# A change to a kernel

A Trainium2 kernel in raw Bass. Each change is traced through the code before it is run; then its result is given, and at the end why.

## The inputs

From the reference program:

~~~python
D_MODEL = 1024
BATCH = 1
SEQ = 512
DEPTH = 1
N_Q_HEADS = 16
N_KV_HEADS = 2
HEAD_DIM = 64
Q_PER_KV = N_Q_HEADS // N_KV_HEADS
WINDOW = 128
BLOCK = 128
ROPE_THETA = 500000.0
ROPE_DIM = HEAD_DIM // 4
ATTN_W = N_Q_HEADS * HEAD_DIM
KV_W = N_KV_HEADS * HEAD_DIM
CONV_CH = D_MODEL
CONV_WIDTH = 31
D_FF = 2816
PLE_DIM = 256
EPS = 1e-6
NEG_INF = -1e30
SPLIT_SIZES = (ATTN_W, KV_W, KV_W, 2 * CONV_CH, 2 * D_MODEL)
D_IN = sum(SPLIT_SIZES)
CHUNK = 64
MIX_WIDTH = D_MODEL
POOL_WIDTH = MIX_WIDTH // 2
POOL_WINDOWS = (2, 4, 8, 16)
POOL_GROUPS = len(POOL_WINDOWS)
POOL_GROUP_DIM = POOL_WIDTH // POOL_GROUPS
DN_WIDTH = MIX_WIDTH - POOL_WIDTH
DN_HEADS = 4
DN_HEAD_DIM = DN_WIDTH // DN_HEADS
CONV_K = 4
IN_COLS = POOL_WIDTH + 4 * DN_WIDTH + 2 * DN_HEADS
MEM_LEN = 256
XA_HEADS = 4
XA_HEAD_DIM = D_MODEL // XA_HEADS
D_FF_2 = 4 * D_MODEL
_drawn_inputs = setup_inputs
def setup_inputs(seed=0):
    out = dict(first_inputs(seed))
    for name, value in second_inputs(seed + 1).items():
        if name != "x":
            out[name + "_2"] = value
    return out
def setup_inputs(seed=0):
    import zlib
    import numpy as np
    out = dict(_drawn_inputs(seed))
    spreads = {}
    factors = {'q_norm': 8.0,
     'k_norm': 8.0,
     'sinks': 8.0,
     'dw_b': 4.417,
     'conv_ln_g': 2.899,
     'conv_ln_b': 8.0,
     'ffn2_norm': 2.922,
     'ple_gate_norm': 5.893,
     'a_log_2': 3.201,
     'dt_bias_2': 8.0,
     'dn_out_norm_g_2': 4.824,
     'norm_xattn_g_2': 8.0,
     'mem_norm_g_2': 8.0,
     'norm_mlp_g_2': 7.014}
    for name, (base, spread) in spreads.items():
        noise = np.random.default_rng([zlib.crc32(name.encode()), seed]).standard_normal(out[name].shape)
        drawn = base * np.exp(spread * noise) if base else spread * noise
        out[name] = __import__('jax').numpy.asarray(drawn.astype(out[name].dtype))
    for name, factor in factors.items():
        out[name] = (out[name] * factor).astype(out[name].dtype)
    return out
~~~

## The kernel

This version passes the check below. Parts that the changes do not touch are left out, as marked.

~~~python
import numpy as np
T, D = 512, 1024
EPS = 1e-6
NHEAD, NKV = 16, 2
DFF, DFF2, MEM = 2816, 4096, 256
DNH = 4
NEG = -1e30
def gain_layout():
    out, at = {}, 0
    for name, n in (("ffn1_norm", 8), ("mix_norm", 8), ("q_norm", 1), ("k_norm", 1), ("sinks", 16),
                    ("dw_w", 248), ("dw_b", 8), ("conv_ln_g", 8), ("conv_ln_b", 8), ("ffn2_norm", 8),
                    ("ple_norm", 8), ("ple_gate_norm", 8), ("norm_mix_g_2", 8), ("pool_scale_2", 4),
# ... lines 13 to 17 left out
def shape_constants():
# ... lines 19 to 46 left out
    c2 = np.zeros((128, 1088), np.float32)
    j, i = np.arange(128)[:, None], np.arange(128)[None, :]
    c2[:, 0:128] = j <= i
    for lv in range(7):
# ... lines 51 to 68 left out
    def tick(self, kind, *names, by=1):
        kind = f"{self.tag}_{kind}"
        self.count[kind] = self.count.get(kind, 0) + by
        for name in names:
            assert name not in self.book.new, name
            self.book.new[name] = kind, self.count[kind]
        return self.sem(kind), by
    def wait_ge(self, *name):
        if self.book.known is None:
            return
        kind, value = self.book.known[name]
        if self.met.get(kind, 0) < value:
            self.met[kind] = value
            self.e.wait_ge(self.sem(kind), value)
def build(nc, io, book, plan):
# ... lines 84 to 88 left out
    MUL, ADD, SUB = ALU.mult, ALU.add, ALU.subtract
    GL, GN = gain_layout()
    ctx = ExitStack()
    with ctx:
# ... lines 93 to 95 left out
        def at(name, off, shape, dt=F32):
            n = 2 if dt == BF16 else 4
            for s in shape[1:]:
                n *= s
            assert base + off + n <= limit, (name, base + off + n - limit)
            return nc.alloc_sbuf_tensor_at(name, shape, dt, offset=base + off)
# ... lines 102 to 109 left out
        RAWS, WS = 3, 3
# ... lines 111 to 115 left out
        scr = [glob(f"scr{i}", [128, T]) for i in range(6)]
# ... lines 117 to 121 left out
        CB = cursor[0]
# ... lines 123 to 125 left out
        c2 = at("c2", CB, [128, 1088])
        PB = CB + 5376
        ident, ones, epsc = cg[:, 0:128], cg[:, 128:256], cg[:, 256:257]
        perm, ropeC, ropeS = c1[:, 0:128], c1[:, 128:640], c1[:, 640:1152]
        inclT = c2[:, 0:128]
# ... lines 131 to 152 left out
        ph, pl = at("ph", PB + 71424, [128, 2, T], F32R), at("pl", PB + 75520, [128, 2, T], F32R)
        eb = at("eb", PB + 79616, [128, 8, T])
        H2h, H2l = at("H2h", PB + 32768, [128, 8, T], F32R), at("H2l", PB + 49152, [128, 8, T], F32R)
        off = [PB]
        def ph2(name, shape, dt=F32):
            n = 4
            for s_ in shape[1:]:
                n *= s_
            off[0] += n
# ... lines 162 to 167 stand in the diff
        TT = ph2("TT", [128, 4, 4, 128])
        o_Xm = off[0]
        Xm = ph2("Xm", [128, 4, 4, 128])
        vb = ph2("vb", [128, 4, 4, 128])
        aT = ph2("aT", [128, 4, 4, 128])
        rows = ph2("rows", [128, 2, T])
        o_up = off[0]
# ... lines 175 to 184 stand in the diff
        vm = ph2("vm", [128, 2, D])
        qx = ph2("qx", [128, 8, T])
        mem = at("mem", off[0], [128, 8, MEM])
# ... lines 188 to 191 left out
        def cols(name, n):
            if name not in small_at:
                small_at[name] = small_next[0]
                small_next[0] += n
                assert small_next[0] <= 512
            return small[:, small_at[name]:small_at[name] + n]
        def gcol(name, j=0, n=1):
            a = GL[name][0] + j
            return gains[:, a:a + n]
# ... lines 201 to 216 left out
        def ps(key):
            return banks[bank_of[key]]
# ... lines 219 to 231 left out
        def tensor_program(pe):
# ... lines 233 to 242 left out
            def piece(name, row, nk, cols, width=128):
# ... lines 244 to 247 left out
                lo = wlo[i % WS][:, :].rearrange("p (k c) -> p k c", c=width)
                return i, h, lo
            def gemm(key, name, row, nk, cols, xh, xl, xn, k0=0, n=T, part=None, pin=False):
# ... lines 251 to 254 left out
                while k < nk:
                    m = min(8, nk - k)
                    i, h, lo = piece(name, row + k, m, cols)
                    pe.wait_ge("whi", i)
                    for kk in range(m):
                        at_ = k0 + k + kk
                        pe.wait_ge("hi", xn, at_)
                        pe.wait_ge("lo", xn, at_)
# ... lines 263 to 300 left out
            pe.wait_ge("ld", "cg")
# ... lines 302 to 315 left out
            pe.wait_ge("ld", "c1")
# ... lines 317 to 352 left out
            def scores(i):
                n, kv, pr = groups[i]
                lo = 128 if n == 0 else 0
# ... lines 356 to 442 left out
            def conv4(i):
                gemm(("cv", i), "w_in_2", 0, 8, [(512 + 128 * i, 128)], Hh, Hl, "mix2")
            def other(what, i):
                gemm((what, i), "w_in_2", 0, 8, [({"pi": 0, "zg": 2048}[what] + 128 * i, 128)], Hh, Hl, "mix2")
            def qk_columns(*tiles):
                for i in tiles:
                    pe.wait_ge("qk_sq", i)
                    columns(("qk", i), scr[3 + i % 3], ps(("cols", "k" if i >= 4 else "q")), 4, 4 * (i % 4))
            conv4(4)
            norm_columns("mix2")
            conv4(5)
            norm_R("mix2")
            conv4(6)
            conv4(7)
# ... lines 457 to 470 stand in the diff
            pe.wait_ge("drow")
            for b in range(4):
                sl = slice(128 * b, 128 * b + 128)
                e.matmul(bt2[:, 4 * b:4 * b + 4], brow[:, sl], cg[0:4, 0:4], start=True, stop=True)
                e.matmul(bt[:, 4 * b:4 * b + 4], grow[:, sl], cg[32:36, 32:36], start=True, stop=True)
                ins = e.matmul(bt[:, 16 + 4 * b:20 + 4 * b], drow[:, sl], cg[32:36, 32:36], start=True, stop=True)
            ins.then_inc(*pe.tick("sums", ("bt",)))
# ... lines 478 to 483 left out
            def chunk(h):
                bg = take(("bg", h))
                e.matmul(bg[:, :], cg[32:36, 32 + h:33 + h].to_broadcast([4, 128]), grow, start=True, stop=True).then_inc(*pe.tick("rows", ("bg", h)))
                bb = take(("bb", h))
                e.matmul(bb[:, :], cg[0:4, h:h + 1].to_broadcast([4, 128]), brow, start=True, stop=True).then_inc(*pe.tick("rows", ("bb", h)))
                kk, kq = take(("kk", h)), take(("kq", h))
                pe.wait_ge("qk", 4 + h)
                for blk in range(4):
                    sl, sq = slice(128 * blk, 128 * blk + 128), slice(4 + 128 * blk, 132 + 128 * blk)
                    ins = e.matmul(kk[:, sl], qkv[:, 4 + h, sq], qkv[:, 4 + h, sq], start=True, stop=True)
                ins.then_inc(*pe.tick("kk", ("kk", h)))
                pe.wait_ge("qk", h)
                for blk in range(4):
                    sl, sq = slice(128 * blk, 128 * blk + 128), slice(4 + 128 * blk, 132 + 128 * blk)
                    ins = e.matmul(kq[:, sl], qkv[:, 4 + h, sq], qkv[:, h, sq], start=True, stop=True)
                ins.then_inc(*pe.tick("kk", ("kq", h)))
# ... lines 500 to 503 left out
            chunk(0)
            conv4(8)
            chunk(1)
            conv4(9)
            chunk(2)
            chunk(3)
            conv4(10)
            def turned(key, h, src):
                b = take(key)
# ... lines 513 to 520 stand in the diff
                    for blk in range(4):
# ... lines 522 to 528 stand in the diff
                        ins = e.matmul(c_[:, 128 * blk:128 * blk + 128], Xm[:, h, blk, :], TT[:, h, blk, :], start=True, stop=True)
                    ins.then_inc(*pe.tick("inv", ("itt", lv, h)))
            def turn_T(lv):
                for h in range(4):
                    pe.wait_ge("TT", lv, h)
                    turned(("tt", lv, h), h, lambda blk: TT[:, h, blk, :])
            turn_T(0)
            conv4(11)
            level(1)
            turn_T(1)
            other("zg", 0)
            level(2)
# ... lines 541 to 559 stand in the diff
                pe.wait_ge("whi", i_p)
                pe.wait_ge("hi", "pool", g)
                pe.wait_ge("lo", "pool", g)
                e.matmul(b[:, :], wp_h[:, g, :], Hh[:, g, :], start=True, stop=False)
                e.matmul(b[:, :], wp_h[:, g, :], Hl[:, g, :], start=False, stop=False)
# ... lines 565 to 570 stand in the diff
                pe.wait_ge("vb", h)
                for blk in range(4):
                    ins = e.matmul(b[:, 128 * blk:128 * blk + 128], TT[:, h, blk, :], vb[:, h, blk, :], start=True, stop=True)
                ins.then_inc(*pe.tick("uw", ("u", h)))
                pe.wait_ge("kbg", h)
                for blk in range(4):
                    ins = e.matmul(c_[:, 128 * blk:128 * blk + 128], kbg[:, h, blk, :], TT[:, h, blk, :], start=True, stop=True)
# ... lines 578 to 588 left out
            for c in range(4):
                cur, v_ = St[c % 2], vn[c % 2]
                new = lambda h: u_[:, h, 0, :] if c == 0 else v_[:, h, :]
                if c:
                    b = take(("wS", c))
                    pe.wait_ge("wT", 3)
                    pe.wait_ge("St", c)
                    for h in range(4):
                        ins = e.matmul(b[:, 128 * h:128 * h + 128], wT[:, h, c, :], cur[:, h, :], start=True, stop=True)
                    ins.then_inc(*pe.tick("rule", ("wS", c)))
                    on_columns(c - 1)
                    if c >= 2:
# ... lines 601 to 608 stand in the diff
                    pe.wait_ge("kdec", 3)
                    for h in range(4):
                        ins = e.matmul(b[:, 128 * h:128 * h + 128], kdec[:, h, c, :], new(h), start=True, stop=True)
                    ins.then_inc(*pe.tick("rule", ("kv", c)))
                if c == 0:
                    pool_out(2)
                    pool_out(3)
                o = take(("o", c))
                for h in range(4):
                    oo = o[:, 128 * h:128 * h + 128]
                    pe.wait_ge("qg", h)
                    pe.wait_ge("aT", h)
# ... lines 621 to 639 left out
            def v_x(half, between):
                two = [take(("xv", half, 0)), take(("xv", half, 1))]
                for m in range(4):
                    if m in between:
                        between[m]()
                    i, h, lo = piece("w_xv_2", 2 * m, 2, [(512 * half, 512)], 512)
# ... lines 646 to 672 left out
            def pv_x(h):
                pe.wait_ge("vm", h // 2)
                pe.wait_ge("PX", h, 1)
                for kk in range(2):
# ... lines 677 to 679 left out
                    ins.then_inc(*pe.tick("pv", ("xpv", 2 * h + kk)))
# ... lines 681 to 715 left out
        def sync_program(sp):
            e = sp.e
            before = {}
            def load(key, dst, src):
                e.dma_start(dst, src).then_inc(*sp.tick(f"ld_{key}", ("ld", key), by=16))
            def weights(upto):
                for i in range(before.get("at", 0), min(upto, len(plan))):
# ... lines 723 to 730 left out
                    if is_early(i):
                        sp.wait_ge("kept", i)
                        sp.wait_ge("piece", i - WS)
                        e.dma_start(wlo[i % WS][:, 0:n].bitcast(F32), early_at(i)).then_inc(*sp.tick(f"lo{i % WS}", ("wlo", i), by=16))
# ... lines 735 to 773 left out
        def scalar_program(act):
# ... lines 775 to 784 left out
            def after(key):
                weights(ends[key] + 2)
# ... lines 787 to 793 left out
            def high(dst, src, xn, k, *more):
                e.copy(dst, src).then_inc(*act.tick("hi", ("hi", xn, k), *more))
# ... lines 796 to 885 left out
            for tile in range(9):
                after(("rope", tile))
                rope(tile)
                if tile == 0:
# ... lines 890 to 892 left out
                    for b in range(4):
                        for par in range(2):
                            ins = e.activation(vp[:, b, :, par, 64 * par:64 * par + 64],
                                               ps("vt")[:, 128 * b:128 * b + 128].rearrange("p (h d) -> p h d", h=2), AF.Copy,
                                               scale=cols(("r", "mix"), 4)[:, b:b + 1])
# ... lines 898 to 900 left out
            def soft(i):
                n, kv, pr = groups[i]
                lo = 128 if n == 0 else 0
# ... lines 904 to 909 left out
                for u in range(2):
                    for par in range(2):
                        h = 2 * u + par
                        b = ps(("sc", i, par))
                        ins = e.activation(P4[:, h, lo:256], b[:, 256 * u + lo:256 * u + 256], AF.Exp, bias=nm[:, h:h + 1],
                                           scale=fac[:, h:h + 1], accum_out=sm[:, h:h + 1])
# ... lines 916 to 924 left out
            def turn(i):
# ... lines 926 to 928 left out
                for kb in range(1 if n == 0 else 0, 2):
                    act.wait_ge("tr", i, kb)
                    e.copy(PT[:, kb, :, 2 * pr:2 * pr + 2, :], ps(("tr", i, kb))[:, :].rearrange("p (h a c) -> p h a c", h=2, a=2)).then_inc(
                        *act.tick("pt", ("pt", i, kb), ("free", ("tr", i, kb))))
            def pv(i):
# ... lines 934 to 937 left out
                e.copy(aoh[:, j:j + 2, 128 * n:128 * n + 128], ps(("pv", i))[:, 0:256].rearrange("p (j c) -> p j c", j=2)).then_inc(*act.tick("hi", *names))
# ... lines 939 to 962 left out
            def ln_silu(j):
                act.wait_ge("ln", j)
                e.activation(upad[:, j, 32:544], upad[:, j, 32:544], AF.Silu, bias=gcol("conv_ln_b", j), scale=gcol("conv_ln_g", j)).then_inc(*act.tick("silu", ("c", j)))
# ... lines 966 to 973 left out
            for j in range(8):
                after(("ap", j))
                if j == 1:
                    act.wait_ge("cols", "ln")
                    e.activation(cols("mu", 4), ps(("cols", "ln"))[:, 0:4], AF.Copy, scale=1.0 / D).then_inc(*act.tick("sd", ("mu",), ("free", ("cols", "ln"))))
# ... lines 979 to 991 left out
            for j in range(8):
                after(("cp", j))
                act.wait_ge("m", j)
                act.wait_ge("lo", "c", 7)
                high(moh[:, j, :], scr[j % 3][:, :], "mo", j)
            for j in range(8):
                after(("wo", j))
                if j == 4:
                    act.wait_ge("ld", "p")
# ... lines 1001 to 1054 left out
            def conv4(i):
                s = scr[i % 3][:, :] if i < 8 else vb[:, i - 8, :, :].rearrange("p b c -> p (b c)")
                act.wait_ge("cv_c", i)
                e.activation(qkv[:, i, 4:516], s, AF.Silu).then_inc(*act.tick("silu", ("cv", i)))
            def qk_square(i):
                act.wait_ge("cv", i)
                if i in (4, 6):
                    act.wait_ge("sum", "mix2", 7)
                elif i != 5:
                    act.wait_ge("cols", ("qk", {7: 4, 0: 6, 1: 7, 2: 5, 3: 0}[i]))
                e.activation(scr[3 + i % 3][:, :], qkv[:, i, 4:516], AF.Square).then_inc(*act.tick("sq", ("qk_sq", i)))
            def qk_deviation(key, last):
                act.wait_ge("cols", ("qk", last))
                e.activation(cols(("sd", key), 16), ps(("cols", key))[:, 0:16], AF.Sqrt, bias=epsc, scale=1.0).then_inc(
                    *act.tick("sd", ("sd", key), ("free", ("cols", key))))
            after(("cv", 5))
            deviation("mix2", 4, 1.0 / D)
            norm_R("mix2", "gate")
# ... lines 1073 to 1081 stand in the diff
            ea = cols("ea", 2)[32:36, :]
            a1, a2 = zt[32:36, 0, :], zt[32:36, 1, :]
            act.wait_ge("ab_r")
# ... lines 1085 to 1087 left out
            act.wait_ge("ab1")
            e.activation(a2, a2, AF.Exp, scale=-1.0).then_inc(*act.tick("ab", ("ab2",)))
            e.activation(ea[:, 0:1], alog, AF.Exp).then_inc(*act.tick("ab", ("ea",)))
# ... lines 1091 to 1103 stand in the diff
            conv4(3)
# ... lines 1105 to 1111 stand in the diff
            qk_deviation("q", 3)
            e.activation(tc[:, 48:80], ps("bt")[:, 0:32], AF.Exp).then_inc(*act.tick("tc", ("tc",), ("free", "bt")))
# ... lines 1114 to 1122 stand in the diff
                e.activation(zt[:, i, :], zt[:, i, :], AF.Silu).then_inc(*act.tick("silu", ("z", i)))
            after(("pi", 3))
            chunk(0)
            after(("cv", 8))
            chunk(1)
            after(("cv", 9))
            chunk(2)
            chunk(3)
            after(("cv", 10))
            def turn_T(lv):
                for h in range(4):
                    act.wait_ge("tt", lv, h)
                    if lv == 0:
                        act.wait_ge("qg", h)
                    e.copy(flat(Tm, h), ps(("tt", lv, h))[:, :]).then_inc(*act.tick("Tm", ("Tm", lv, h), ("free", ("tt", lv, h))))
            def level(lv):
                for h in range(4):
                    act.wait_ge("ix", lv, h)
# ... lines 1141 to 1147 stand in the diff
            turn_T(1)
            after(("zg", 0))
            level(2)
            turn_T(2)
            after(("zg", 1))
            for i in range(8, 12):
                conv4(i)
            level(3)
            turn_T(3)
            after(("zg", 2))
            level(4)
            turn_T(4)
            after(("zg", 3))
# ... lines 1161 to 1194 stand in the diff
                if c >= 2:
                    act.wait_ge("spread", ("on", c - 2))
# ... lines 1197 to 1199 left out
            def yd_high(c):
                act.wait_ge("on", c)
                names = [("hi", "yd", h) for h in range(4)] if c == 3 else []
                e.copy(Ydh[:, :, 128 * c:128 * c + 128], scr[4 + c % 2][:, :].rearrange("p (h c) -> p h c", h=4)).then_inc(*act.tick("hi", ("ydh", c), *names))
# ... lines 1204 to 1215 left out
            for j in range(8):
                after(("w2", j))
                act.wait_ge("x", "w2", j)
                if j == 0:
                    act.wait_ge("gemm", ("po", 3))
                    act.wait_ge("cols", "mix2")
                norm_tile("xq", "norm_xattn_g_2", j, x[:, j, :], Hh)
            def q_x(j):
# ... lines 1224 to 1226 left out
                e.copy(qx[:, j, :], ps(("xq", j))[:, :]).then_inc(*act.tick("qx", ("qx", j), ("free", ("xq", j))))
            def soft_x(h):
# ... lines 1229 to 1232 left out
                for n in range(4):
                    ins = e.activation(P[:, n, :], ps(("xs", h, n // 2))[:, 256 * (n % 2):256 * (n % 2) + 256], AF.Exp,
                                       bias=nm[:, n:n + 1], scale=cols("r16", 4)[:, n:n + 1], accum_out=sm[:, n:n + 1])
                    if n % 2:
                        ins.then_inc(*act.tick("soft", ("free", ("xs", h, n // 2)), *([("xexp", h)] if n == 3 else [])))
            def turn_x(h):
                for mb in range(2):
# ... lines 1240 to 1242 left out
                    e.copy(PX[h % 2][:, mb, :], ps(("xt", h, mb))[:, :]).then_inc(*act.tick("PX", ("PX", h, mb), ("free", ("xt", h, mb))))
            def pv_x(h):
                for kk in range(2):
                    act.wait_ge("xpv", 2 * h + kk)
                    high(axh[:, 2 * h + kk, :], ps(("xo_", h, kk))[:, :], "ax", 2 * h + kk)
            def v_x(half):
                act.wait_ge("gemm", ("xv", half))
                act.wait_ge("r", "mem")
                for a in range(2):
                    e.activation(vm[:, a, 512 * half:512 * half + 512], ps(("xv", half, a))[:, :], AF.Copy,
                                 scale=cols(("r", "mem"), 2)[:, a:a + 1]).then_inc(
# ... lines 1254 to 1258 left out
            act.wait_ge("ld", "mem")
# ... lines 1260 to 1318 left out
        def vector_program(dve):
            e = dve.e
            before = {}
            def weights(upto):
                for i in range(before.get("at", 0), min(upto, len(plan))):
                    n = plan[i]["n"]
                    h, src = whi[i % WS][:, 0:n], raw[i % RAWS][:, 0:n]
                    if not is_early(i):
# ... lines 1327 to 1330 left out
                        e.tensor_tensor(wlo[i % WS][:, 0:n], src, h.bitcast(F32), SUB).then_inc(*dve.tick("wlo", ("wlo", i)))
                    before["at"] = i + 1
            def make_early(n):
                for m in range(before.get("early", 0), min(before.get("early", 0) + n, len(early_pieces()))):
# ... lines 1335 to 1338 left out
                    e.tensor_tensor(lo2[m % 2][:, :], raw2[m % 2][:, :], hi2[:, :].bitcast(F32), SUB).then_inc(*dve.tick("lo2", ("lo2", m)))
                    before["early"] = m + 1
            def after(key):
                weights(ends[key] + 2)
            def low(dst, src, hi, xn, k, *more):
                dve.wait_ge("hi", xn, k)
                e.tensor_tensor(dst, src, hi.bitcast(F32), SUB).then_inc(*dve.tick("lo", ("lo", xn, k), *more))
# ... lines 1346 to 1524 left out
            def soft(i):
                n, kv, pr = groups[i]
                lo = 128 if n == 0 else 0
# ... lines 1528 to 1549 left out
            def pv(i):
                n, kv, pr = groups[i]
                j, sl = 4 * kv + 2 * pr, slice(128 * n, 128 * n + 128)
# ... lines 1553 to 1639 left out
            for j in range(8):
                after(("pl", j))
                dve.wait_ge("gemm", ("pl", j))
                e.tensor_copy(eb[:, j, :], ps(("pl", j))[:, :]).then_inc(*dve.tick("eb", ("eb", j), ("free", ("pl", j))))
# ... lines 1644 to 1647 left out
            def unit(j):
# ... lines 1649 to 1651 left out
                e.scalar_tensor_tensor(out=eb[:, j, :], in0=eb[:, j, :], scalar=gcol("ple_norm", j), in1=ps(("R", "e"))[:, :], op0=MUL, op1=MUL).then_inc(
# ... lines 1653 to 1695 left out
            flat = lambda t, h: t[:, h, :, :].rearrange("p b c -> p (b c)")
            def conv4_in(i):
                dve.wait_ge("R", "mix2")
                dve.wait_ge("gemm", ("cv", i))
                times_R(qkv[:, i, 4:516], ps(("cv", i))[:, :], "cv", ("cv_r", i), ("free", ("cv", i)))
            def conv4(i):
                s = scr[i % 3][:, :] if i < 8 else flat(vb, i - 8)
                dve.wait_ge("cv_r", i)
                if i == 4:
                    dve.wait_ge("qkv0")
                for k in range(4):
                    src, wk = qkv[:, i, 1 + k:513 + k], gcol("conv_w_2", 4 * i + k)
                    if k == 0:
                        if i < 8 and i not in (4, 5, 6):
                            dve.wait_ge("cv", {7: 4, 0: 6, 1: 7, 2: 5, 3: 0}[i])
                        ins = e.tensor_scalar(s, src, wk, None, MUL)
                    else:
                        dve.wait_ge("cv_k", i, k - 1)
                        ins = e.scalar_tensor_tensor(out=s, in0=src, scalar=wk, in1=s, op0=MUL, op1=ADD)
                    ins.then_inc(*dve.tick("cv", ("cv_k", i, k), *([("cv_c", i)] if k == 3 else [])))
            def qk_diagonals(key, first, tiles):
                r = reciprocal(key, 16)
                for i in range(4):
                    diagonal(("qk", first + i), r[:, 4 * i:4 * i + 4], flat(tiles, i), "r", key)
            def unit_qk(i):
                sc = 128.0 ** -0.5 if i < 4 else 1.0
                dve.wait_ge("spread", ("qk", i))
                e.scalar_tensor_tensor(out=qkv[:, i, 4:516], in0=qkv[:, i, 4:516], scalar=sc, in1=ps(("R", ("qk", i)))[:, :], op0=MUL, op1=MUL).then_inc(
                    *dve.tick("qk", ("qk", i), ("free", ("R", ("qk", i)))))
# ... lines 1725 to 1756 left out
            for c in range(4):
                sl = slice(128 * c, 128 * c + 128)
                ins = e.tensor_tensor_scan(grow[:, sl], cg[32:36, 128:256], a1[:, sl], 0.0, MUL, ADD)
            ins.then_inc(*dve.tick("ab", ("ab_g",)))
            gv, dv = (r_.rearrange("p (c t) -> p c t", t=128) for r_ in (grow, drow))
            dve.wait_ge("ab_g")
            e.tensor_tensor(dv, gv[:, :, 127:128].to_broadcast([4, 4, 128]), gv, SUB).then_inc(*dve.tick("ab", ("drow",)))
# ... lines 1764 to 1780 stand in the diff
            after(("pi", 1))
            pool_in(1)
# ... lines 1783 to 1791 stand in the diff
                m = c2[:, 128 + 128 * lv:256 + 128 * lv].unsqueeze(1).to_broadcast([128, 4, 128])
                if lv:
# ... lines 1794 to 1797 left out
                else:
                    dve.wait_ge("L", h)
                    dve.wait_ge("cv", 3)
                    dve.wait_ge("cols", ("qk", 3))
# ... lines 1802 to 1826 stand in the diff
                e.tensor_tensor(TT[:, h, :, :], idb, scr[h][:, :].rearrange("p (b c) -> p b c", b=4), SUB).then_inc(*dve.tick("TT", ("TT", 0, h)))
                block(1, h)
# ... lines 1829 to 1831 left out
            def level(lv):
                for h in range(4):
                    dve.wait_ge("itt", lv, h)
                    if lv >= 2:
                        dve.wait_ge("tt", lv - 1, h)
                    dve.wait_ge("TT", lv - 1, h)
                    e.tensor_tensor(TT[:, h, :, :], TT[:, h, :, :], ps(("itt", lv, h))[:, :].rearrange("p (b c) -> p b c", b=4), SUB).then_inc(
                        *dve.tick("TT", ("TT", lv, h), ("free", ("itt", lv, h))))
# ... lines 1840 to 1842 left out
            def pool(g):
                w = 2 << g
                two, sh = (scr[4], scr[5]), 1
                for lv in range(g + 1):
                    s, p = two[lv % 2], two[(lv + 1) % 2]
                    if lv == 0:
                        dve.wait_ge("pi_r", g)
                        dve.wait_ge("up1")
                        if g:
                            dve.wait_ge("pl", g - 1)
# ... lines 1853 to 1860 left out
                e.tensor_tensor(s[:, 0:16], s[:, 0:16], c2[:, 1024 + 16 * g:1040 + 16 * g], MUL).then_inc(*dve.tick("pool", ("pool_c", g)))
                dve.wait_ge("pool_c", g)
# ... lines 1863 to 1871 stand in the diff
            pool_in(3)
            chunk(0)
            after(("cv", 8))
            conv4_in(8)
            chunk(1)
            after(("cv", 9))
            conv4_in(9)
            chunk(2)
# ... lines 1880 to 1890 left out
            conv4(10)
            conv4(11)
            level(2)
            blocks_of(3)
            after(("zg", 1))
            zgate(1)
            pool(0)
# ... lines 1898 to 1922 stand in the diff
                low(Hl[:, g, :], up[:, g, 16:528], Hh[:, g, :], "pool", g)
            weights(ends["zg", 3] + 2)
            level(6)
            for h in range(4):
                dve.wait_ge("w", h)
# ... lines 1928 to 1934 stand in the diff
                diagonal(("on", c), r, scr[c % 2], "r", ("on", c))
            def on_unit(c):
                s3 = scr[4 + c % 2][:, :].rearrange("p (h c) -> p h c", h=4)
                sl = slice(128 * c, 128 * c + 128)
# ... lines 1939 to 1952 left out
                e.tensor_tensor(Ydl[:, :, sl], s3, Ydh[:, :, sl].bitcast(F32), SUB).then_inc(*dve.tick("lo", ("ydl", c), *names))
            def new_state(c):
                cur, nxt = St[c % 2], St[(c + 1) % 2]
                dve.wait_ge("kv", c)
                if c == 0:
                    dve.wait_ge("lo", "pool", 3)
# ... lines 1959 to 1971 left out
            for c in range(1, 4):
# ... lines 1973 to 1975 left out
                e.tensor_tensor(vn[c % 2][:, :, :], u_[:, :, c, :], ps(("wS", c))[:, :].rearrange("p (h c) -> p h c", h=4), SUB).then_inc(
# ... lines 1977 to 1987 left out
            for j in range(8):
# ... lines 1989 to 1991 left out
                if j == 0:
                    dve.wait_ge("gemm", ("po", 3))
# ... lines 1994 to 2018 left out
            dve.wait_ge("ld", "mem")
# ... lines 2020 to 2094 left out
            for j in range(8):
                xj = x[:, j, :]
                e.scalar_tensor_tensor(out=xj, in0=xj, scalar=gcol("final_norm_g_2", j), in1=ps(("R", "last"))[:, :], op0=MUL, op1=MUL).then_inc(
                    *dve.tick("out", ("out", j)))
        def pool_program(pool):
# ... lines 2100 to 2102 left out
            pool.wait_ge("kept", early_pieces()[-1])
            e.memset(vp[:, :, :, :, :], 0.0).then_inc(*pool.tick("zero", ("vp0",)))
            pool.wait_ge("gemm", ("pg", 7))
# ... lines 2106 to 2111 stand in the diff
            tensor_program(Engine(e, "pe", book, make))
        if plan is None:
# ... lines 2114 to 2133 left out
def kernel(**inputs):
# ... lines 2135 to 2137 left out
    glob, c1, c2, mask = shape_constants()
# ... lines 2139 to 2172 left out
~~~

## The check

Each version is built for the chip and then run in the instruction-level simulator with its race detector on. The run must end, and the outputs must be finite and agree with the reference within bounds. A version can fail by a data race, a semaphore race, a deadlock, NaN or inf, wrong values, a read of memory that it has not written, or a refusal by the build. The simulator fills memory that was never written with NaN and refuses most reads of bytes that still belong to an earlier tile. The race detector takes semaphore waits and drains, with what follows from them, as order. Queue order serves between TensorE's matmuls and transposes, except in the row-tile case below; on another engine it does not order a compute instruction's write after an earlier compute instruction's read, whatever the distance. It also counts as data races, when nothing orders them, two engines on one PSUM bank and 32-partition quadrant, reads included; two matmuls from different row tiles of one tiling mode into one bank and quadrant; and two Pool instructions in which different Q7 cores both read or both write the same 16 partitions, the cores being counted from each operand's start partition. A wait on an engine's compute instruction covers its earlier compute instructions. Most reads of SBUF or PSUM bytes last written under another tensor's name are refused, padding included.

## Change 1, to the kernel above

~~~diff
--- before.py
+++ after.py
@@ -162,6 +162,7 @@
             return at(name, off[0] - n, shape, dt)
         qkv = ph2("qkv", [128, 12, 516])
         zt = ph2("zt", [128, 4, T])
+        o_LT = off[0]
         LT = ph2("LT", [128, 4, 4, 128])
         Tm = ph2("Tm", [128, 4, 4, 128])
         o_TT = off[0]
@@ -175,10 +176,10 @@
         up = ph2("up", [128, 4, 528])
         St = [at(f"St{i}", o_up + 2048 * i, [128, 4, 128]) for i in range(2)]
         vn = [at(f"vn{i}", o_up + 4096 + 2048 * i, [128, 4, 128]) for i in range(2)]
-        kdec, u_, wT = LT, vb, Tm
-        kbg = at("kbg", PB + 8 * 2064, [128, 4, 4, 128])
+        u_, wT = vb, Tm
+        kbg, kdec = at("kbg", PB + 8 * 2064, [128, 4, 4, 128]), at("kdec", PB + 4 * 2064, [128, 4, 4, 128])
         Yph, Ypl = at("Yph", o_Xm, [128, 4, T], F32R), at("Ypl", o_TT, [128, 4, T], F32R)
-        Ydh, Ydl = at("Ydh", PB + 8 * 2064, [128, 4, T], F32R), at("Ydl", PB + 4 * 2064, [128, 4, T], F32R)
+        Ydh, Ydl = at("Ydh", PB + 8 * 2064, [128, 4, T], F32R), at("Ydl", o_LT, [128, 4, T], F32R)
         off[0] = PB
         mh, ml = ph2("mh", [128, 8, MEM], F32R), ph2("ml", [128, 8, MEM], F32R)
         kT = ph2("kT", [128, 8, MEM])
@@ -457,14 +458,14 @@
             gemm("ab", "w_in_2", 0, 8, [(2560, 4), (None, 28), (2564, 4), (None, 92)], Hh, Hl, "mix2")
             conv4(0)
             take(("cols", "k"), pin=True)
-            qk_columns(4, 5, 6)
+            qk_columns(4, 5)
             conv4(1)
-            qk_columns(7)
+            qk_columns(6, 7)
             ring.append(bank_of["cols", "k"])
             conv4(2)
+            conv4(3)
             for i in range(4, 8):
                 spread(("qk", i), LT[:, i - 4, :, :].rearrange("p b c -> p (b c)"))
-            conv4(3)
             brow, grow, drow = rows[0:4, 0, :], rows[32:36, 0, :], rows[32:36, 1, :]
             bt, bt2 = take("bt"), take("bt2")
             pe.wait_ge("brow")
@@ -513,8 +514,8 @@
                 for blk in range(4):
                     ins = e.transpose(b[:, 128 * blk:128 * blk + 128], src(blk), ident)
                 ins.then_inc(*pe.tick("turn", key))
-            def level(lv):
-                for h in range(4) if lv else ():
+            def level(lv, between=lambda: None):
+                for h in range(4):
                     b = take(("ix", lv, h))
                     pe.wait_ge("held", lv, h)
                     pe.wait_ge("Tm", lv - 1, h)
@@ -522,7 +523,8 @@
                         sl = slice(128 * blk, 128 * blk + 128)
                         ins = e.matmul(b[:, sl], scr[h][:, sl], Tm[:, h, blk, :], start=True, stop=True)
                     ins.then_inc(*pe.tick("inv", ("ix", lv, h)))
-                for h in range(4) if lv else ():
+                between()
+                for h in range(4):
                     pe.wait_ge("Xm", lv, h)
                     c_ = take(("itt", lv, h))
                     for blk in range(4):
@@ -541,19 +543,18 @@
             turn_T(2)
             other("zg", 1)
             level(3)
+            for h in range(4):
+                pe.wait_ge("cv", 8 + h)
+                turned(("vv", h), h, lambda blk: qkv[:, 8 + h, 4 + 128 * blk:132 + 128 * blk])
             turn_T(3)
             other("zg", 2)
             level(4)
             for h in range(4):
-                pe.wait_ge("cv", 8 + h)
-                turned(("vv", h), h, lambda blk: qkv[:, 8 + h, 4 + 128 * blk:132 + 128 * blk])
+                turned(("kt", h), h, lambda blk: qkv[:, 4 + h, 4 + 128 * blk:132 + 128 * blk])
             turn_T(4)
             other("zg", 3)
             level(5)
-            for h in range(4):
-                turned(("kt", h), h, lambda blk: qkv[:, 4 + h, 4 + 128 * blk:132 + 128 * blk])
             turn_T(5)
-            level(6)
             i_p, wp_h, wp_l = piece("w_pool_2", 0, 4, [(0, 128)])
             def pool_out(g):
                 b = take(("po", g))
@@ -565,6 +566,7 @@
                 pe.wait_ge("wlo", i_p)
                 e.matmul(b[:, :], wp_l[:, g, :], Hh[:, g, :], start=False, stop=True).then_inc(
                     *pe.tick("gemm", ("gemm", ("po", g)), *([("piece", i_p)] if g == 3 else [])))
+            level(6, lambda: (pool_out(0), pool_out(1)))
             for h in range(4):
                 b, c_ = take(("u", h)), take(("w", h))
                 pe.wait_ge("TT", 6, h)
@@ -601,8 +603,6 @@
                         first_half(c - 2)
                     pe.wait_ge("vn", c)
                 else:
-                    pool_out(0)
-                    pool_out(1)
                     pe.wait_ge("u_", 3)
                 if c < 3:
                     b = take(("kv", c))
@@ -1073,9 +1073,11 @@
             for i in (4, 5):
                 conv4(i)
                 qk_square(i)
-            for i in (6, 7):
-                after(("cv", i))
-                conv4(i)
+            after(("cv", 6))
+            conv4(6)
+            qk_square(6)
+            after(("cv", 7))
+            conv4(7)
             after("ab")
             brow, grow, drow = rows[0:4, 0, :], rows[32:36, 0, :], rows[32:36, 1, :]
             alog = gains[32:36, GL["a_log_2"][0]:GL["a_log_2"][0] + 1]
@@ -1091,13 +1093,14 @@
             act.wait_ge("ab2")
             e.activation(a2, a2, AF.Ln, bias=1.0).then_inc(*act.tick("ab", ("ab3",)))
             after(("cv", 0))
-            qk_square(6)
             qk_square(7)
             conv4(0)
+            after(("cv", 1))
             qk_square(0)
             qk_deviation("k", 7)
             for i in (1, 2):
-                after(("cv", i))
+                if i == 2:
+                    after(("cv", 2))
                 conv4(i)
                 qk_square(i)
             after(("cv", 3))
@@ -1105,7 +1108,7 @@
             tc = cols("tc", 96)
             act.wait_ge("bt")
             e.copy(tc[:, 0:16], ps("bt2")[:, 0:16]).then_inc(*act.tick("tc", ("tc0",), ("free", "bt2")))
-            e.copy(tc[:, 16:48], ps("bt")[:, 0:32]).then_inc(*act.tick("tc", ("tc1",)))
+            e.activation(cols("ng", 16), ps("bt")[:, 0:16], AF.Copy, scale=-1.0).then_inc(*act.tick("tc", ("ng",)))
             after(("pi", 0))
             qk_square(3)
             after(("pi", 1))
@@ -1114,9 +1117,11 @@
             after(("pi", 2))
             flat = lambda t, h: t[:, h, :, :].rearrange("p b c -> p (b c)")
             def chunk(h):
-                act.wait_ge("dt", h)
-                e.activation(flat(Xm, h), flat(Xm, h), AF.Exp).then_inc(*act.tick("decay", ("decay", h)))
                 act.wait_ge("bg", h)
+                act.wait_ge("ng")
+                for blk in range(4):
+                    ins = e.activation(Xm[:, h, blk, :], ps(("bg", h))[:, 128 * blk:128 * blk + 128], AF.Exp, bias=cols("ng", 16)[:, 4 * blk + h:4 * blk + h + 1])
+                ins.then_inc(*act.tick("decay", ("decay", h)))
                 e.activation(flat(Tm, h), ps(("bg", h))[:, :], AF.Exp).then_inc(*act.tick("decay", ("eg", h), ("free", ("bg", h))))
             def zgate(i):
                 act.wait_ge("zg_r", i)
@@ -1141,7 +1146,6 @@
                     if lv >= 2:
                         act.wait_ge("itt", lv - 1, h)
                     e.copy(flat(Xm, h), ps(("ix", lv, h))[:, :]).then_inc(*act.tick("Xm", ("Xm", lv, h), ("free", ("ix", lv, h))))
-            tc_col = lambda a, blk, h: tc[:, a + 4 * blk + h:a + 4 * blk + h + 1]
             turn_T(0)
             after(("cv", 11))
             level(1)
@@ -1161,34 +1165,34 @@
             for i in range(4):
                 zgate(i)
             level(5)
-            for h in range(4):
-                act.wait_ge("kt", h)
-                act.wait_ge("held", 6, h)
-                for blk in range(4):
-                    ins = e.activation(kdec[:, h, blk, :], ps(("kt", h))[:, 128 * blk:128 * blk + 128], AF.Copy, scale=tc_col(64, blk, h))
-                ins.then_inc(*act.tick("kdec", ("kdec", h)))
-            turn_T(5)
             weights(ends["zg", 3] + 2)
-            level(6)
             for g in range(4):
                 act.wait_ge("pl", g)
                 if g == 0:
                     act.wait_ge("gemm", ("zg", 3))
                 high(Hh[:, g, :], up[:, g, 16:528], "pool", g)
+            turn_T(5)
+            level(6)
+            po = (4, 5, 2, 3)
             def pool_out(g):
                 act.wait_ge("gemm", ("po", g))
-                if g >= 2:
-                    act.wait_ge("lo", "yp", g - 2)
-                e.activation(scr[2 + g % 2][:, :], ps(("po", g))[:, :], AF.Copy, scale=gcol("pool_scale_2", g)).then_inc(
+                act.wait_ge("pl", 3)
+                e.activation(scr[po[g]][:, :], ps(("po", g))[:, :], AF.Copy, scale=gcol("pool_scale_2", g)).then_inc(
                     *act.tick("po", ("po", g), ("free", ("po", g))))
+            def pool_high(g):
                 act.wait_ge("po", g)
                 act.wait_ge("w", 3)
-                high(Yph[:, g, :], scr[2 + g % 2][:, :], "yp", g)
+                high(Yph[:, g, :], scr[po[g]][:, :], "yp", g)
+            pool_out(0)
+            pool_out(1)
             for h in range(4):
                 act.wait_ge("u", h)
                 e.copy(flat(u_, h), ps(("u", h))[:, :]).then_inc(*act.tick("u", ("u_", h), ("free", ("u", h))))
-            for g in range(4):
+            pool_high(0)
+            pool_high(1)
+            for g in (2, 3):
                 pool_out(g)
+                pool_high(g)
             weights(ends["w2", 0, "first"] + 1)
             def on_square(c):
                 act.wait_ge("o", c)
@@ -1764,17 +1768,17 @@
             after(("cv", 1))
             conv4_in(1)
             conv4(1)
-            qk_diagonals("k", 4, LT)
             after(("cv", 2))
             conv4_in(2)
             conv4(2)
+            qk_diagonals("k", 4, LT)
             after(("cv", 3))
-            for i in range(4, 8):
-                unit_qk(i)
             conv4_in(3)
             conv4(3)
             tc = cols("tc", 96)
             after(("pi", 0))
+            for i in range(4, 8):
+                unit_qk(i)
             pool_in(0)
             dve.wait_ge("tc")
             e.tensor_tensor(tc[:, 80:96], tc[:, 0:16], tc[:, 48:64], MUL).then_inc(*dve.tick("tc", ("beg",)))
@@ -1783,9 +1787,10 @@
             qk_diagonals("q", 0, aT)
             after(("pi", 2))
             pool_in(2)
-            def tcol(what, blk, h):
-                a = {"beta": 0, "g": 16, "eg": 48, "dec": 64, "beg": 80}[what] + 4 * blk + h
-                return tc[:, a:a + 1]
+            def tcol(what, h):
+                a = {"beta": 0, "dec": 64, "beg": 80}[what]
+                return tc[:, a:a + 16].rearrange("p (b h) -> p b h", h=4)[:, :, h].unsqueeze(2).to_broadcast([128, 4, 128])
+            p4 = lambda key: ps(key)[:, :].rearrange("p (b c) -> p b c", b=4)
             eglast = cols("eglast", 16)
             idb = ident.unsqueeze(1).to_broadcast([128, 4, 128])
             def block(lv, h):
@@ -1802,25 +1807,17 @@
                 e.tensor_tensor(scr[h][:, :].rearrange("p (b c) -> p b c", b=4), LT[:, h, :, :], m, MUL).then_inc(*dve.tick("held", ("held", lv, h)))
             def chunk(h):
                 dt_, eg, L3, a3 = flat(Xm, h), flat(Tm, h), flat(LT, h), flat(aT, h)
-                dve.wait_ge("bg", h)
-                dve.wait_ge("tc1")
-                for blk in range(4):
-                    sl = slice(128 * blk, 128 * blk + 128)
-                    ins = e.tensor_scalar(dt_[:, sl], ps(("bg", h))[:, sl], tcol("g", blk, h), 0.0, SUB, ALU.min)
-                ins.then_inc(*dve.tick("decay", ("dt", h)))
                 dve.wait_ge("eg", h)
                 e.tensor_copy(eglast[:, 4 * h:4 * h + 4], eg.rearrange("p (c t) -> p c t", t=128)[:, :, 127]).then_inc(*dve.tick("decay", ("el", h)))
                 dve.wait_ge("kk", h)
-                e.tensor_tensor(L3, dt_, ps(("kk", h))[:, :], MUL).then_inc(*dve.tick("chunk", ("L0", h), ("free", ("kk", h))))
+                e.scalar_tensor_tensor(out=L3, in0=dt_, scalar=1.0, in1=ps(("kk", h))[:, :], op0=ALU.min, op1=MUL).then_inc(*dve.tick("chunk", ("L0", h), ("free", ("kk", h))))
                 dve.wait_ge("kq", h)
-                e.tensor_tensor(a3, dt_, ps(("kq", h))[:, :], MUL).then_inc(*dve.tick("chunk", ("a0", h), ("free", ("kq", h))))
+                e.scalar_tensor_tensor(out=a3, in0=dt_, scalar=1.0, in1=ps(("kq", h))[:, :], op0=ALU.min, op1=MUL).then_inc(*dve.tick("chunk", ("a0", h), ("free", ("kq", h))))
                 dve.wait_ge("bb", h)
                 dve.wait_ge("L0", h)
                 e.tensor_tensor(L3, L3, ps(("bb", h))[:, :], MUL).then_inc(*dve.tick("chunk", ("L", h), ("free", ("bb", h))))
                 if h == 0:
                     dve.wait_ge("ld", "c2")
-                dve.wait_ge("a0", h)
-                e.tensor_tensor(aT[:, h, :, :], aT[:, h, :, :], inclT.unsqueeze(1).to_broadcast([128, 4, 128]), MUL).then_inc(*dve.tick("chunk", ("aT", h)))
                 block(0, h)
                 e.tensor_tensor(qkv[:, h, 4:516], qkv[:, h, 4:516], eg, MUL).then_inc(*dve.tick("chunk", ("qg", h)))
                 dve.wait_ge("held", 0, h)
@@ -1863,9 +1860,13 @@
                 e.scalar_tensor_tensor(out=up[:, g, 16:528], in0=s[:, :], scalar=1.0 / w, in1=up[:, g, 16:528], op0=MUL, op1=SUB).then_inc(*dve.tick("pool", ("pl", g)))
             def values(h):
                 dve.wait_ge("vv", h)
-                for blk in range(4):
-                    ins = e.tensor_scalar(vb[:, h, blk, :], ps(("vv", h))[:, 128 * blk:128 * blk + 128], tcol("beta", blk, h), None, MUL)
-                ins.then_inc(*dve.tick("vb", ("vb", h), ("free", ("vv", h))))
+                e.tensor_tensor(vb[:, h, :, :], p4(("vv", h)), tcol("beta", h), MUL).then_inc(*dve.tick("vb", ("vb", h), ("free", ("vv", h))))
+            def keys(h):
+                dve.wait_ge("kt", 3)
+                dve.wait_ge("beg")
+                dve.wait_ge("vv", 3)
+                e.tensor_tensor(kbg[:, h, :, :], p4(("kt", h)), tcol("beg", h), MUL).then_inc(*dve.tick("kbg", ("kbg", h)))
+                e.tensor_tensor(kdec[:, h, :, :], p4(("kt", h)), tcol("dec", h), MUL).then_inc(*dve.tick("kbg", ("kdec", h), ("free", ("kt", h))))
             for i in range(4):
                 unit_qk(i)
             after(("pi", 3))
@@ -1898,25 +1899,20 @@
             pool(1)
             level(3)
             blocks_of(4)
+            for h in range(4):
+                values(h)
             after(("zg", 2))
             zgate(2)
             pool(2)
             level(4)
             blocks_of(5)
             for h in range(4):
-                values(h)
+                keys(h)
             after(("zg", 3))
             zgate(3)
             pool(3)
             level(5)
             blocks_of(6)
-            for h in range(4):
-                dve.wait_ge("kt", h)
-                dve.wait_ge("beg")
-                dve.wait_ge("kdec", h)
-                for blk in range(4):
-                    ins = e.tensor_scalar(kbg[:, h, blk, :], ps(("kt", h))[:, 128 * blk:128 * blk + 128], tcol("beg", blk, h), None, MUL)
-                ins.then_inc(*dve.tick("kbg", ("kbg", h), ("free", ("kt", h))))
             for g in range(4):
                 if g == 0:
                     dve.wait_ge("gemm", ("zg", 3))
@@ -1928,7 +1924,7 @@
                 e.tensor_copy(flat(wT, h), ps(("w", h))[:, :]).then_inc(*dve.tick("wT", ("wT", h), ("free", ("w", h))))
             def pool_low(g):
                 dve.wait_ge("po", g)
-                low(Ypl[:, g, :], scr[2 + g % 2][:, :], Yph[:, g, :], "yp", g)
+                low(Ypl[:, g, :], scr[(4, 5, 2, 3)[g]][:, :], Yph[:, g, :], "yp", g)
             def on_diagonal(c):
                 r = reciprocal(("on", c), 4)
                 dve.wait_ge("cols", ("on", c))
@@ -2106,6 +2102,10 @@
             pool.wait_ge("x", "pg", 7)
             e.memset(qkv[:, :, 0:4], 0.0).then_inc(*pool.tick("zero", ("qkv0",)))
             e.memset(up[:, :, 0:16], 0.0).then_inc(*pool.tick("zero", ("up1",)))
+            pool.wait_ge("ld", "c2")
+            for h in range(4):
+                pool.wait_ge("a0", h)
+                e.tensor_tensor(aT[:, h, :, :], aT[:, h, :, :], inclT.unsqueeze(1).to_broadcast([128, 4, 128]), MUL).then_inc(*pool.tick("aT", ("aT", h)))
         block = ctx.enter_context(nc.Block())
         @block.tensor
         def _(e):
~~~

### Trace

1. The diff in order.
- Layout: `o_LT` is named; `kdec` leaves LT for `PB + 4 * 2064`; `Ydl` moves from there to `o_LT`.
- TensorE, tiles 4 to 7: `qk_columns` splits 4,5 / 6,7, and `conv4(3)` goes ahead of the four spreads.
- TensorE `level` gains `between`; the vv and kt transposes move one level earlier; `pool_out(0)` and `pool_out(1)` run inside level 6.
- ScalarE: `qk_square(6)` earlier, `after(("cv", 1))` hoisted, `ng` replaces `tc1`, and `chunk` takes the exponential from PSUM with a bias.
- ScalarE: kdec work removed; pool highs before `turn_T(5)`; po staged in scr 4, 5, 2, 3.
- VectorE: `qk_diagonals` and `unit_qk` later, clamp after the exponential, broadcast `tcol`, new `keys`, `values` earlier, `pool_low` slots.
- Pool: the aT mask.

2. Do the new overlays fit? A qkv slot is 516*4 = 2064 bytes. kdec spans PB+8256 to PB+16448, inside slots 4 to 7 (to 16512). kbg starts at 16512. `keys(h)` waits `("kt", 3)`, so all four transposes reading slots 4 to 7 have finished, and `("vv", 3)` does the same for slots 8 to 11 under kbg. The kk and kq matmuls precede kt on TensorE. The Pool memset of columns 0:4 was waited for by `dve.wait_ge("qkv0")`. Every kdec byte read was written under that name.

3. Ydl over LT: 32960 to 41152, exactly LT. The last LT readers are the VectorE products for `held 6`. VectorE queue order does not settle a write after a read. However, TensorE waits `held 6`, runs ix then itt, and VectorE waits `("itt", 6, h)`, which orders it. Later, qx (32768 to 49152) covers Ydl, but its writer follows the xq gemm, behind w2 on TensorE. ml (8192 to 16384) overlaps kdec; its writer is in left-out lines, but VectorE's `new_state` waits `("kv", c)`.

4. Square slots: tiles 4, 5, 6, 7, 0 use scr 4, 5, 3, 4, 3. The early square of 6 writes scr[3], which no earlier square holds. Tile 7 waits cols 4 and tile 0 waits cols 6. Can tile 0's wait jam? TensorE reaches columns 6 after `conv4(1)`, which needs cv1's weights; ScalarE has run `after(("cv", 1))` beforehand. Columns 7 needs square 7, issued before. No cycle.

5. Banks around the spreads. TensorE takes cv2, cv3, four R banks, bt, bt2. `unit_qk` now frees the R banks only after VectorE's `after(("pi", 0))`, whose high halves come from ScalarE after its `act.wait_ge("bt")`. If bt or bt2 needed an R bank, that would be a cycle. With a ring of six or more, bt and bt2 reuse at worst cv2's and cv3's banks, freed by `conv4_in(2)` and `conv4_in(3)` before that point. A ring of five would jam. The ring's construction is left out, so this stays a small open risk.

6. `ng`: bt column 4*b+h is grow transposed, so `ng[4*blk+h]` is -g of that partition. Xm then holds exp(g_t - g_p), as before. The wait on `ng` covers the same-engine read. The four activations write Xm before `decay` and `eg`; VectorE waits `eg`, a later tick of the same kind. Xm's earlier tenant H2l was read by TensorE before bg, and TensorE waits `drow` from VectorE. `cols("ng", 16)` adds 16 of 512 columns; the total is not printed.

7. Clamp after the exponential: for t < p the exponent is positive, since g accumulates negative terms. The old line applied `0.0 ... ALU.min` first, so its exponential never exceeded 1. The new one is unclamped; `op0=ALU.min` with 1.0 makes the consumed value the same, even from infinity. Can Xm itself become infinite? That needs more than about 88 of decay inside one 128-token block, or about 0.7 per token. `a_log_2` and `dt_bias_2` are scaled by 3.201 and 8, but their base draw is not shown. This cannot be closed: an infinity on the way is possible, though no output would carry it.

8. aT mask on Pool: operands are SBUF only, and Pool waits `ld c2` and `("a0", h)`. Each core touches its own partitions. TensorE waits `("aT", h)`, now ticked by Pool. VectorE does not touch aT[h] afterwards in the printed lines.

9. Broadcast `tcol`: 16 columns viewed as (b h), column h, give [128, 4], broadcast to [128, 4, 128]; element blk is column a+4*blk+h, as before. One input is PSUM, the other SBUF, which the Trainium skill's PSUM page allows for VectorE (at most one tensor input from PSUM). `dec` is tc 64:80, written by the `tc` instruction VectorE has waited for.

10. vv after level 3: `cv 8+h` comes from ScalarE's `conv4(8..11)`, issued before its level 3. `values(h)` overwrites vb[h], whose ScalarE reader precedes cv 8+h, which TensorE waited for. `values` and `keys` free their banks before the following zgate, and `blocks_of` precedes them without depending on the later turn in the printed lines.

11. Level 6: TensorE runs ix, po 0 and 1, then itt. Pool highs come before ScalarE's `turn_T(5)`; VectorE's lows and weights come before its `level(6)`. All inputs exist before itt is needed.

12. po in scr[4] and scr[5]: `act.wait_ge("pl", 3)` closes the pooling use. `on_unit` later writes scr[4 + c%2]: could it overtake `pool_low(0)`, now that the `("lo", "yp", g-2)` wait is gone? The old wait forced `pool_low(0)` and `pool_low(1)` to be issued ahead of on_square, and so ahead of `on_diagonal(0)`; otherwise the old code would have hung. Their VectorE order is unchanged in the diff. `on_diagonal` takes a reciprocal and waits on its tick, which covers the earlier reads. ScalarE's pool_high reads precede on_square, on which cols on 0 depend. scr[2] and scr[3] keep their old po 2 and 3 roles; `gemm po 2` covers the ix 6 reads.

13. Weighing: no certain fault emerges. The first in order would be a bank cycle at bt, unlikely; the stronger doubt is an infinite Xm before the clamp, decided by undrawn numbers. The riskiest new access is kdec over the key slots, closed by `dve.wait_ge("kt", 3)`. The forecast is a pass, with inf on the way as the main alternative.

Verdict before the run: it passes the check (chance of passing: 66 in 100).

### Result

The version produced NaN or inf.

~~~text
NonfiniteError: dt.float32@ps1_set:[[512, 128], [1, 128]]_acted has 8128 nonfinite elements, 49.609375%
~~~

## Trying a fix

Step 7 foresaw this. `ps1_set` likely names the `bg` bank: 128 partitions of 512-word step, 128 columns. Nonfinite 8128 = 128*127/2, 49.609375% of 16384: every t < p overflows in the unclamped Exp. The clamp must precede Exp; ScalarE's Relu can supply it.

~~~diff
--- before.py
+++ after.py
@@ -1109,5 +1109,5 @@
             act.wait_ge("bt")
             e.copy(tc[:, 0:16], ps("bt2")[:, 0:16]).then_inc(*act.tick("tc", ("tc0",), ("free", "bt2")))
-            e.activation(cols("ng", 16), ps("bt")[:, 0:16], AF.Copy, scale=-1.0).then_inc(*act.tick("tc", ("ng",)))
+            e.copy(tc[:, 16:32], ps("bt")[:, 0:16]).then_inc(*act.tick("tc", ("tc1",)))
             after(("pi", 0))
             qk_square(3)
@@ -1119,8 +1119,10 @@
             def chunk(h):
                 act.wait_ge("bg", h)
-                act.wait_ge("ng")
+                act.wait_ge("tc1")
                 for blk in range(4):
-                    ins = e.activation(Xm[:, h, blk, :], ps(("bg", h))[:, 128 * blk:128 * blk + 128], AF.Exp, bias=cols("ng", 16)[:, 4 * blk + h:4 * blk + h + 1])
-                ins.then_inc(*act.tick("decay", ("decay", h)))
+                    ins = e.activation(Xm[:, h, blk, :], ps(("bg", h))[:, 128 * blk:128 * blk + 128], AF.Relu, bias=tc[:, 16 + 4 * blk + h:17 + 4 * blk + h], scale=-1.0)
+                ins.then_inc(*act.tick("decay", ("dt", h)))
+                act.wait_ge("dt", h)
+                e.activation(flat(Xm, h), flat(Xm, h), AF.Exp, scale=-1.0).then_inc(*act.tick("decay", ("decay", h)))
                 e.activation(flat(Tm, h), ps(("bg", h))[:, :], AF.Exp).then_inc(*act.tick("decay", ("eg", h), ("free", ("bg", h))))
             def zgate(i):
~~~

Relu gives max(g_p - g_t, 0), so Exp with scale -1 stays at or below 1, the old clamped value. The `dt` wait orders the in-place Exp after four Relu writes. g uses tc columns 16:32, which nothing printed still uses, and the 16 `ng` columns go. The later min with 1.0 becomes harmless. The remaining risk is a race or refusal in the moved pool, key and mask work, which the overflow may have hidden; a pass remains likelier. Chance of passing: 72 in 100.

The patched version passed the check.

The run confirms that bounding the exponent cures the overflow, and the rest of change 1 passes with it; the patched version was not run on a chip. Given up is the direct exponential from PSUM: for `Xm`, each head now takes four `AF.Relu` passes, a wait and one `AF.Exp`. The two `op0=ALU.min` with 1.0 are left redundant, and both products could return to plain `MUL`. Reading the message's bank as `bg` was an inference.

## Why change 1 failed

The check's "NaN or inf" decides: the run shows it applied to an activation's result, so VectorE's later minimum comes too late. Before the change, `SUB, ALU.min` with 0.0 capped the exponent ahead of ScalarE.

On a chip (not run) the minimum with 1.0 should give 1 for infinity or a large finite value, and the t < p entries are masked later. So likely only the checker objects.

The trace in hindsight. Step 7 reached the mechanism and then left it: "an infinity on the way is possible, though no output would carry it". Step 13 ranked it below a pass, as "decided by undrawn numbers". That no output would carry it was no defence under a check that refuses infinity on the way.

The printed code gave reason for more doubt, although the base draws are not shown. Step 7's own threshold, about 0.7 of decay per token across 127 tokens, is low, and the inputs scale `a_log_2` by 3.201 and `dt_bias_2` by 8.0; `a_log_2` is exponentiated for the decay. The result exceeds even that threshold: every neighbouring pair of the block overflows.

Step 6 is false where it says Xm holds exp(g_t - g_p) "as before"; before, the exponent was capped at zero, as step 7 then says. Step 5's bank cycle, left as a small risk, did not occur: the patched version keeps that ordering and passes.

To carry over. When a change moves a clamp from before an exponential to after it, bound the raw exponent over every entry, those that will be masked included, using the scaled inputs. A later minimum or mask does not satisfy a check that refuses infinity in intermediates.
